# A change to a kernel

A Trainium2 kernel in raw Bass. Each change is traced through the code before it is run; then its result is given, and at the end why.

## The inputs

From the reference program:

~~~python
D_MODEL = 1024
BATCH = 1
SEQ = 256
DEPTH = 2
GRID_W = 64
CTX_LEN = 256
HEAD_DIM = D_MODEL // 16
N_ATT_HEADS = 6
N_ATT_KV = 2
N_NA_HEADS = 4
N_RET_HEADS = 6
ATT_Q = N_ATT_HEADS * HEAD_DIM
ATT_KV = N_ATT_KV * HEAD_DIM
NA_W = N_NA_HEADS * HEAD_DIM
RET_W = N_RET_HEADS * HEAD_DIM
MIX_W = ATT_Q + NA_W + RET_W
IN_COLS = ATT_Q + 2 * ATT_KV + 3 * NA_W + 4 * RET_W
Q_BLOCK = 128
NA_WIN_ROWS = 8
NA_WIN_COLS = 16
RET_CHUNK = 128
ROPE_THETA = 10000.0
N_EXPERTS = 16
N_EXPERT_GROUPS = 4
TOP_GROUPS = 1
TOP_K = 2
D_EXPERT = 512
EPS = 1e-6
NEG_INF = -1e30
kernel_name = 'hybrid_diffusion_trunk'
_drawn_inputs = setup_inputs
def setup_inputs(seed: int = 0) -> dict:
    key = jax.random.key(seed)
    ks = jax.random.split(key, 21)
    nrm = jax.random.normal
    f = jnp.float32
    sd = D_MODEL ** -0.5
    decay_init = jnp.log(2.0 ** (5.0 + jnp.arange(N_RET_HEADS, dtype=f)) - 1.0)
    return {
        'x': nrm(ks[0], (BATCH, SEQ, D_MODEL), f),
        'c': nrm(ks[1], (BATCH, D_MODEL), f),
        'ctx': nrm(ks[2], (BATCH, CTX_LEN, D_MODEL), f),
        'c_ctx': nrm(ks[3], (D_MODEL,), f),
        'w_ada': nrm(ks[4], (DEPTH, D_MODEL, 6 * D_MODEL), f) * (0.5 * sd),
        'b_ada': 0.02 * nrm(ks[5], (DEPTH, 6 * D_MODEL), f),
        'norm1_g': 1.0 + 0.02 * nrm(ks[6], (DEPTH, D_MODEL), f),
        'norm2_g': 1.0 + 0.02 * nrm(ks[7], (DEPTH, D_MODEL), f),
        'w_in': nrm(ks[8], (DEPTH, D_MODEL, IN_COLS), f) * sd,
        'q_norm_g': 1.0 + 0.02 * nrm(ks[9], (DEPTH, HEAD_DIM), f),
        'k_norm_g': 1.0 + 0.02 * nrm(ks[10], (DEPTH, HEAD_DIM), f),
        'na_rpb': 0.1 * nrm(ks[11], (DEPTH, N_NA_HEADS, 2 * NA_WIN_ROWS - 1, 2 * NA_WIN_COLS - 1), f),
        'ret_decay': decay_init[None, None, :] + 0.05 * nrm(ks[12], (DEPTH, 2, N_RET_HEADS), f),
        'mix_g': 1.0 + 0.02 * nrm(ks[13], (DEPTH, MIX_W), f),
        'w_out': nrm(ks[14], (DEPTH, MIX_W, D_MODEL), f) * MIX_W ** -0.5,
        'w_router': nrm(ks[15], (D_MODEL, N_EXPERTS), f) * sd,
        'b_router': 0.01 * nrm(ks[16], (N_EXPERTS,), f),
        'w_exp1': nrm(ks[17], (DEPTH, N_EXPERTS, D_MODEL, D_EXPERT), f) * sd,
        'w_exp3': nrm(ks[18], (DEPTH, N_EXPERTS, D_MODEL, D_EXPERT), f) * sd,
        'w_exp2': nrm(ks[19], (DEPTH, N_EXPERTS, D_EXPERT, D_MODEL), f) * D_EXPERT ** -0.5,
        'final_g': 1.0 + 0.02 * nrm(ks[20], (D_MODEL,), f),
    }
def setup_inputs(seed=0):
    import zlib
    import numpy as np
    out = dict(_drawn_inputs(seed))
    spreads = {}
    factors = {'q_norm_g': 8.0, 'k_norm_g': 8.0, 'na_rpb': 2.988, 'mix_g': 2.745, 'final_g': 2.939}
    for name, (base, spread) in spreads.items():
        noise = np.random.default_rng([zlib.crc32(name.encode()), seed]).standard_normal(out[name].shape)
        drawn = base * np.exp(spread * noise) if base else spread * noise
        out[name] = __import__('jax').numpy.asarray(drawn.astype(out[name].dtype))
    for name, factor in factors.items():
        out[name] = (out[name] * factor).astype(out[name].dtype)
    return out
~~~

## The kernel

This version passes the check below. Parts that the changes do not touch are left out, as marked.

~~~python
from contextlib import ExitStack
import numpy as np
import concourse.bass as bass
from concourse import mybir
F32 = mybir.dt.float32
I32 = mybir.dt.int32
U32 = mybir.dt.uint32
ALU = mybir.AluOpType
ACT = mybir.ActivationFunctionType
X_AXIS = mybir.AxisListType.X
P = 128
D = 1024
DEPTH = 2
# ... lines 14 to 16 left out
NT = (SEQ + CTX) // P
LT = SEQ // P
HD = 64
GRID_W = 64
IN_COLS = 2944
# ... lines 22 to 26 left out
HALF = 512
# ... lines 28 to 33 left out
SLOT_T = [N_EXP + n for n in OV_MAX]
RING = 6
N_ADA, N_WIN, N_WOUT, N_MOE = 12, 6, 2, 3 * N_EXP
ADA_START = range(0, 4)
ADA_NORM = range(4, 6)
# ... lines 39 to 45 left out
STREAM = [("ada", ADA_START), ("ada", ADA_NORM), ("win", 0), ("ada", ADA_RET), ("ada", ADA_MERGE[0]), ("wout", 0),
# ... lines 47 to 49 left out
for _kind, _what in STREAM:
    if _kind == "ada":
        for _job in _what:
            _ada_first[_job] = _b
            _b += 1
    else:
# ... lines 56 to 62 stand in the diff
    return min(HALF, IN_COLS - n * HALF)
def needed(l, t, n):
    width = win_cols(n)
    if t < q_tiles(l):
        return [(0, width)]
    out = []
    for a, b in ((A_K, N_Q), (N_K, R_Q), (R_K, R_G)):
        a, b = max(a - n * HALF, 0), min(b - n * HALF, width)
# ... lines 71 to 76 left out
ROWS_BEFORE = {}
_n = 0
for _l in range(DEPTH):
    for _what, _count in (("norm1", NT), ("merge", q_tiles(_l)), ("norm2", q_tiles(_l))):
        ROWS_BEFORE[_l, _what] = _n
        _n += _count
PAIRS = {
    "A": [(A_Q + 128 * i, True) for i in range(3)] + [(A_K, False)],
# ... lines 85 to 87 left out
PAIR_SLOT = {"A": 0, "N": 4, "R": 0}
PAIR_FIRST = {"A": 0, "N": 4, "R": 8}
N_PAIRS = 14
def units(l):
    out = []
    for h in range(6):
        for t in range(q_tiles(l)):
            out.append(dict(q=h % 3, base=64 * (h // 3), k=3, v=A_V + 64 * (h // 3), o=A_Q + 64 * h, t=t, bias=None))
    for h in range(4):
        for t in range(q_tiles(l)):
# ... lines 98 to 106 left out
def ret_jobs(l):
    jobs = [((0, 1), 0, "near"), ((2, 3), 0, "far")]
    return jobs + ([((2, 3), 256, "near")] if l < DEPTH - 1 else [])
# ... lines 110 to 153 left out
def trunk(nc, g, out):
    mod_d = nc.dram_tensor("mod_scratch", [DEPTH, 2, 6 * D], F32).ap()
    rpb_d = nc.dram_tensor("rpb_scratch", [DEPTH * 4 * 15, 128], F32).ap()
    near_d = nc.dram_tensor("bias_scratch", [DEPTH * 4 * 15, GRID_W, GRID_W], F32).ap()
    h2_d = [nc.dram_tensor(f"h2_scratch{l}", [q_tiles(l) * P, D], F32).ap() for l in range(DEPTH)]
    slot_d = [nc.dram_tensor(f"slot_token_scratch{l}", [P * SLOT_T[l], 1], U32).ap() for l in range(DEPTH)]
    y_d = [nc.dram_tensor(f"y_scratch{l}", [P * SLOT_T[l], D], F32).ap() for l in range(DEPTH)]
    with ExitStack() as ctx:
        def sb(name, shape, dt=F32):
            return ctx.enter_context(nc.sbuf_tensor("sb_" + name, shape, dt))
        def sem(name):
            return ctx.enter_context(nc.semaphore(name))
        X = sb("x", [P, NT, D])
        T = sb("transposed", [P, 8, NT * P])
        Z = sb("z", [P, NT * IN_COLS])
# ... lines 169 to 181 left out
        cols = sb("norm_cols", [P, 5, KD])
# ... lines 183 to 188 left out
        rw = sb("route_w", [P, NT, 2])
# ... lines 190 to 192 left out
        z = Z[:].rearrange("p (t c) -> p t c", t=NT)
# ... lines 194 to 202 left out
        ps = ctx.enter_context(nc.psum_tensor("ps", [P, 8, HALF], F32))
        w_full = [sem(f"w_full{i}") for i in range(RING)]
        w_used = sem("w_used")
        in_c, in_x, in_tables, in_const, in_decay = sem("in_c"), sem("in_x"), sem("in_tables"), sem("in_const"), sem("in_decay")
# ... lines 207 to 219 stand in the diff
        fin_in, res_out = sem("fin_in"), sem("res_out")
        dve_step, act_step = sem("dve_step"), sem("act_step")
        pad_zero, eps_set = sem("pad_zero"), sem("eps_set")
        silu_c, decay_u, decay_ready = sem("silu_c"), sem("decay_u"), sem("decay_ready")
        ada_mm, ada_ev = sem("ada_mm"), sem("ada_ev")
        row_sq, row_std, row_ready = sem("row_sq"), sem("row_std"), sem("row_ready")
        rowT_mm, rowT_act, rowT_dve = sem("rowT_mm"), sem("rowT_act"), sem("rowT_dve")
        proj_mm, proj_act, proj_dve = sem("proj_mm"), sem("proj_act"), sem("proj_dve")
# ... lines 228 to 241 left out
        ov_pe = [sem(f"ov_pe{l}") for l in range(DEPTH)]
        ov_act = [sem(f"ov_act{l}") for l in range(DEPTH)]
        ov_dve = [sem(f"ov_dve{l}") for l in range(DEPTH)]
        comb_mul, moe_x, fin_ready = sem("comb_mul"), sem("moe_x"), sem("fin_ready")
# ... lines 246 to 252 stand in the diff
            return MOE0[l] + (m if e == 0 else 3 * e - 1 + 2 * m)
        xg = [Z[:, 1024 * i:1024 * (i + 1)] for i in range(2)]
        xgT = [Z[:, 2048 + 1024 * i:3072 + 1024 * i].rearrange("p (k t) -> p k t", k=KD) for i in range(2)]
        s1 = Z[:, 4096:4608]
# ... lines 257 to 263 stand in the diff
            eng.wait_ge(slots_ready, l + 1)
            n_ov = eng.value_load(ovinfo[0:1, 0:1], min_val=0, max_val=OV_MAX[0])
            with eng.If(n_ov > 0):
                ready()
# ... lines 268 to 275 left out
        def _(sp):
            def load(b, dst, src):
                if b >= RING:
                    sp.wait_ge(w_used, b - RING + 1)
                sp.dma_start(dst, src).then_inc(full(b)[0], 16)
            def slot(b):
                return ring[:, b % RING, :]
            def ada(jobs):
                for job in jobs:
                    b, l, n = ADA_BLOCK[job], job // N_ADA, job % N_ADA
                    load(b, slot(b).rearrange("p (k c) -> p k c", k=KD),
                         g["w_ada"][l].rearrange("(p k) c -> p k c", k=KD)[:, :, n * HALF:(n + 1) * HALF])
# ... lines 288 to 291 left out
            sp.dma_start(c_raw[:, 0, :], g["c"].rearrange("o (p k) -> p (o k)", k=KD)).then_inc(in_c, 16)
            sp.dma_start(c_raw[:, 1, :], g["c_ctx"].rearrange("(p k) -> p k", k=KD)).then_inc(in_c, 16)
            ada(ADA_START)
            ada(ADA_NORM)
            for l in range(DEPTH):
                for n in range(N_WIN):
# ... lines 298 to 304 stand in the diff
                if l == 0:
                    ada(ADA_RET)
                ada(ADA_MERGE[l])
                for n in range(N_WOUT):
                    b = WOUT0[l] + n
                    load(b, slot(b).rearrange("p (k c) -> p k c", k=KD),
                         g["w_out"][l].rearrange("(p k) c -> p k c", k=KD)[:, :, n * HALF:(n + 1) * HALF])
# ... lines 312 to 315 left out
                def turn(e, b0, off):
                    for m, src in enumerate((w13(g["w_exp1"], l, e), w2(l, e - 1), w13(g["w_exp3"], l, e))):
                        b = b0 + m
                        sp.wait_ge(w_used, off + b - RING + 1)
                        sp.dma_start(slot(b), src).then_inc(full(b)[0], 16)
                turn(1, moe_block(l, 1, 0), 0)
                turn(2, moe_block(l, 2, 0), 0)
                with sp.Fori(0, (N_EXP - 4) // 2) as i:
# ... lines 324 to 328 left out
                def ov_tile(t, n_ov):
                    eid = sp.value_load(ovinfo[0:1, 1 + t:2 + t], min_val=0, max_val=N_EXP - 1)
                    for m, src in enumerate((w13(g["w_exp1"], l, eid), w13(g["w_exp3"], l, eid), w2(l, eid))):
                        sp.dma_start(ring[:, m, :], src).then_inc(ov_w_in[l], 16)
                    sp.wait_ge(ov_pe[l], 4 * t + 4)
                    sp.nop()
                overflow(sp, l, ov_tile, lambda: sp.wait_ge(w_used, MOE0[l] + N_MOE))
# ... lines 336 to 338 left out
        def _(pe):
            mm, tp = nc.tensor.matmul, nc.tensor.transpose
            def ada(jobs, bank0=0):
                for job in jobs:
                    b = ADA_BLOCK[job]
                    if job >= 2:
                        pe.wait_ge(ada_ev, job - 1)
# ... lines 346 to 350 left out
            def rows_transposed(n):
                pe.wait_ge(row_ready, n + 1)
                if n >= 2:
                    pe.wait_ge(rowT_act, n - 1)
                    pe.wait_ge(rowT_dve, n - 1)
                src = rowbuf[:, n % 2, :].rearrange("p (c k) -> p k c", k=KD)
                for half in range(2):
                    for q in range(4):
                        last = tp(ps[:, 2 + 2 * (n % 2) + half, q * P:(q + 1) * P], src[:, 4 * half + q, :], ident)
                    last.then_inc(rowT_mm, 1)
            def projection(l):
                first = ROWS_BEFORE[l, "norm1"]
                rows_transposed(first)
                rows_transposed(first + 1)
                pe.wait_ge(ada_ev, (ADA_COMBINE if l else ADA_NORM)[-1] + 1)
                for i, (n, t) in enumerate(PROJ[l]):
                    job, b = PROJ_BEFORE[l] + i, WIN0[l] + n
                    if i < NT:
                        pe.wait_ge(rowT_act, first + t + 1)
                        pe.wait_ge(rowT_dve, first + t + 1)
# ... lines 371 to 373 left out
                    w = ring[:, b % RING, 0:KD * win_cols(n)].rearrange("p (k c) -> p k c", k=KD)
                    bank = ps[:, PROJ_BANKS[job % 4], :]
                    for lo, hi in needed(l, t, n):
                        for k in range(KD):
# ... lines 378 to 385 stand in the diff
            def pairs(l, group):
                for i, (c0, is_q) in enumerate(PAIRS[group]):
                    job = l * N_PAIRS + PAIR_FIRST[group] + i
                    if job >= 4:
                        pe.wait_ge(pair_act if job % 2 == 0 else pair_dve, (job - 4) // 2 + 1)
                    for t in range(q_tiles(l) if is_q else NT):
# ... lines 392 to 397 left out
            def attention(l):
# ... lines 399 to 415 left out
                def probs_transposed(i):
# ... lines 417 to 420 left out
                    for c in range(len(u["keys"])):
                        last = tp(ps[:, 2 + n % 2, c * P:(c + 1) * P],
                                  R2[:, 0, (n % 2) * HALF + c * P:(n % 2) * HALF + (c + 1) * P], ident)
                    last.then_inc(pT_mm, 1)
                def output(i):
# ... lines 426 to 429 left out
                    for c, kt in enumerate(u["keys"]):
                        last = mm(ps[:, 4 + n % 2, 0:HD], R2[:, 1, (n % 2) * HALF + c * P:(n % 2) * HALF + (c + 1) * P],
# ... lines 432 to 442 left out
            def retention(l):
                jobs, nj = ret_jobs(l), len(ret_jobs(l))
                def scores(r):
                    base, pair = HD * (r % 2), r // 2
                    for j, (keys, q0, _) in enumerate(jobs):
# ... lines 448 to 455 left out
                def output(r):
# ... lines 457 to 460 left out
                    for t in range(q_tiles(l)):
                        use = (0, 1) if t < LT else (2,)
                        parts = [(j, kk, kt) for j in use for kk, kt in enumerate(jobs[j][0])]
                        for x, (j, kk, kt) in enumerate(parts):
                            job = RJ_BEFORE[l] + r * nj + j
                            at = (1 - kk) * 256 + (t % LT) * P
                            w = R2[:, (job % 4) // 2, (job % 2) * HALF + at:(job % 2) * HALF + at + P]
# ... lines 468 to 492 left out
            def router(l):
                n = ROWS_BEFORE[l, "norm2"] + q_tiles(l)
                pe.wait_ge(rowT_act, n)
                pe.wait_ge(rowT_dve, n)
                pe.wait_ge(x_upd, 2 * (NT * l + q_tiles(l)))
                for t in range(q_tiles(l)):
# ... lines 499 to 502 left out
            def ranks(l):
                nq = q_tiles(l)
# ... lines 505 to 517 left out
            def moe(l):
# ... lines 519 to 546 left out
                def y(e, i):
# ... lines 548 to 553 left out
                    for half in range(2):
                        for k in range(KF):
                            last = mm(ps[:, 2 + half, :], actT[e % 2][:, k, :],
                                      ring[:, b % RING, k * D + half * HALF:k * D + (half + 1) * HALF],
# ... lines 558 to 578 left out
            def ov_tile(l):
                def tile(t, _):
# ... lines 581 to 598 left out
                    for half in range(2):
                        for k in range(KF):
                            last = mm(ps[:, 2 + half, :], actT[0][:, k, :],
                                      ring[:, 2, k * D + half * HALF:k * D + (half + 1) * HALF],
# ... lines 603 to 609 left out
            ada(ADA_START)
            ada(ADA_NORM)
            pe.wait_ge(in_tables, 16)
            for l in range(DEPTH):
                nq = q_tiles(l)
# ... lines 615 to 621 left out
                pairs(l, "A")
                pairs(l, "N")
                pairs_moved(l, "A")
# ... lines 625 to 631 left out
                if l == 0:
                    pe.wait_ge(ada_ev, ADA_RET[-1] + 1)
                for t in range(2):
                    rows_transposed(ROWS_BEFORE[l, "merge"] + t)
                for t in range(nq):
                    out_projection(l, t)
                    if t + 2 < nq:
                        rows_transposed(ROWS_BEFORE[l, "merge"] + t + 2)
                    if nq > 2 and t == 2:
                        rows_transposed(ROWS_BEFORE[l, "norm2"])
                pe.wait_ge(wout_mm, 2 * (NT * l + nq))
                pe.sem_inc(w_used, N_WOUT)
                for t in range(1 if nq > 2 else 0, nq):
                    rows_transposed(ROWS_BEFORE[l, "norm2"] + t)
# ... lines 646 to 649 left out
                pe.wait_ge(ada_ev, ADA_SLOTS[l][-1] + 1)
# ... lines 651 to 653 left out
        for l in range(DEPTH):
            for what in ("norm1", "norm2"):
                norm_tiles[l, what] = len(norm_tiles)
        NORMS_BEFORE = {(0, "norm1"): 0, (0, "norm2"): NT, (1, "norm1"): NT + q_tiles(0),
                        (1, "norm2"): 2 * NT + q_tiles(0), "final": 2 * NT + q_tiles(0) + q_tiles(1)}
        def h2_stored(n, parity):
            return 16 * sum(m % 2 == parity for l in range(DEPTH)
                            for m in range(ROWS_BEFORE[l, "norm2"], ROWS_BEFORE[l, "norm2"] + q_tiles(l)) if m < n)
        @block.scalar
        def _(act):
            A = nc.scalar.activation
            step = [0]
            def square_sqrt(x, dst, k):
                A(dst, x, ACT.Square, accum_out=ss[:, k:k + 1]).then_inc(row_sq, 1)
                act.wait_ge(row_sq, k + 1)
                A(rstd[:, k:k + 1], ss[:, k:k + 1], ACT.Sqrt, bias=eps[:], scale=1.0 / D).then_inc(row_std, 1)
            def norm_stat(l, what, t):
                n, k = ROWS_BEFORE[l, what] + t, NORMS_BEFORE[l, what] + t
                if what == "norm2":
                    act.wait_ge(x_upd, 2 * (NT * l + t + 1))
                elif l:
                    act.wait_ge(moe_x, sum(q_tiles(m) for m in range(l - 1)) + t + 1)
                if n >= 2:
                    act.wait_ge(rowT_mm, 2 * (n - 1))
                if h2_stored(n, n % 2):
                    act.wait_ge(h2_out[n % 2], h2_stored(n, n % 2))
                square_sqrt(X[:, t, :], rowbuf[:, n % 2, :], k)
            def rows_moved(n, t):
                act.wait_ge(rowT_mm, 2 * n + 1)
                A(T[:, 0:4, t * P:(t + 1) * P], ps[:, 2 + 2 * (n % 2), :].rearrange("p (k c) -> p k c", k=4),
                  ACT.Copy).then_inc(rowT_act, 1)
            def cols_moved(l, t):
                n, s = ROWS_BEFORE[l, "norm1"] + t, 2 * (t // LT)
                act.wait_ge(cols_ready, l + 1)
                act.wait_ge(rowT_mm, 2 * n + 1)
                for k in range(4):
                    last = A(T[:, k, t * P:(t + 1) * P], ps[:, 2 + 2 * (n % 2), k * P:(k + 1) * P], ACT.Identity,
                             bias=cols[:, s + 1, k:k + 1], scale=cols[:, s, k:k + 1])
                last.then_inc(rowT_act, 1)
# ... lines 693 to 702 stand in the diff
                us, before = UNITS[l], UNITS_BEFORE[l]
                def exponentials(i):
                    n, cols = before + i, P * len(us[i]["keys"])
                    act.wait_ge(max_ready, n + 1)
# ... lines 707 to 710 left out
                    A(R2[:, 0, (n % 2) * HALF:(n % 2) * HALF + cols], ps[:, SCORE_BANK[n % 3], 0:cols], ACT.Exp,
                      bias=soft[:, 0, n % 4:n % 4 + 1], accum_out=soft[:, 1, n % 4:n % 4 + 1]).then_inc(probs_ready, 1)
                def transposed_moved(i):
# ... lines 714 to 717 left out
                    A(R2[:, 1, (n % 2) * HALF:(n % 2) * HALF + cols], ps[:, 2 + n % 2, 0:cols],
                      ACT.Copy).then_inc(pT_ev, 1)
# ... lines 720 to 724 left out
            def retention(l):
                lag, ahead = const("lag"), const("ahead")
                def decays(r):
# ... lines 728 to 732 left out
                    A(near, ahead, ACT.Exp, scale=lg[:, 0, f:f + 1]).then_inc(decay_exp, 1)
                    A(far, lag, ACT.Exp, bias=lg[:, 2, f:f + 1], scale=lg[:, 0, f:f + 1]).then_inc(decay_exp, 1)
                    if r:
                        act.wait_ge(w_ready, head)
                    A(T[:, 6, 0:LAGS], behind, ACT.Exp, scale=lg[:, 1, b:b + 1]).then_inc(decay_exp, 1)
                    A(T[:, 7, 0:LAGS], lag, ACT.Exp, bias=lg[:, 2, b:b + 1], scale=lg[:, 1, b:b + 1]).then_inc(decay_exp, 1)
                def moved(r):
                    head, nq = l * N_RH + r, q_tiles(l)
                    act.wait_ge(ro_mm, head + 1)
                    A(z[:, 0:nq, R_Q + HD * r:R_Q + HD * (r + 1)],
                      ps[:, 7 - 2 * (head % 2), 0:nq * HD].rearrange("p (t d) -> p t d", d=HD),
                      ACT.Copy).then_inc(ro_ev, 1)
# ... lines 745 to 747 left out
                for r in range(N_RH):
                    if r + 2 < N_RH:
                        decays(r + 2)
                    if r == 0:
                        for t in range(q_tiles(l)):
                            last = A(z[:, t, R_G:], z[:, t, R_G:], ACT.Silu)
                        last.then_inc(silu_g, 1)
                    moved(r)
            def moe(l):
                def xT_moved(e, i):
                    n = l * N_EXP + e
                    act.wait_ge(xT_mm, i * 4 + (2 * n + 1))
                    A(xgT[e % 2][:, 0:4, :], ps[:, 4, :].rearrange("p (k c) -> p k c", k=4),
                      ACT.Copy).then_inc(xT_act, 1)
                def silu(e, i):
# ... lines 763 to 766 left out
                    A(s1, ps[:, 0, :], ACT.Silu).then_inc(silu_h, 1)
                def aT_moved(e, i):
                    n = l * N_EXP + e
                    act.wait_ge(aT_mm, i * 2 + (n + 1))
                    A(actT[e % 2], ps[:, 6, :].rearrange("p (k c) -> p k c", k=KF), ACT.Copy).then_inc(aT_ev, 1)
                def y_moved(e, i):
# ... lines 773 to 776 left out
                    A(ybuf[e % 2][:, 0:HALF], ps[:, 2, :], ACT.Copy).then_inc(y_act, 1)
# ... lines 778 to 794 left out
            def ov_tile(l):
                def tile(t, _):
                    act.wait_ge(ov_pe[l], 4 * t + 1)
                    A(xgT[0], ps[:, 4:6, :].rearrange("p b (k c) -> p (b k) c", k=4), ACT.Copy).then_inc(ov_act[l], 1)
                    act.wait_ge(ov_pe[l], 4 * t + 2)
                    A(s1, ps[:, 0, :], ACT.Silu).then_inc(ov_act[l], 1)
                    act.wait_ge(ov_pe[l], 4 * t + 3)
                    A(actT[0], ps[:, 6, :].rearrange("p (k c) -> p k c", k=KF), ACT.Copy).then_inc(ov_act[l], 1)
                    act.wait_ge(ov_pe[l], 4 * t + 4)
                    A(ybuf[0].rearrange("p (b c) -> p b c", b=2), ps[:, 2:4, :], ACT.Copy).then_inc(ov_act[l], 1)
# ... lines 805 to 812 stand in the diff
                src = g["x"][0, t * P:(t + 1) * P] if t < LT else g["ctx"][0, (t - LT) * P:(t - LT + 1) * P]
                act.dma_start(X[:, t, :], src).then_inc(in_x, 16)
            act.wait_ge(in_c, 32)
            A(c_col[:].rearrange("p k s -> p s k"), c_raw[:], ACT.Silu).then_inc(silu_c, 1)
            act.wait_ge(decay_u, 1)
            A(lgt[:, 0, :], lgt[:, 0, :], ACT.Exp, scale=-1.0).then_inc(decay_u, 1)
            act.wait_ge(in_x, 16 * NT)
            act.wait_ge(eps_set, 1)
            for l in range(DEPTH):
# ... lines 822 to 835 stand in the diff
                    if i == std_after:
                        act.wait_ge(qk_ss, NT * (l + 1))
                        A(hr[:, :, 0:8], hss[:, :, 0:8], ACT.Sqrt, bias=eps[:], scale=1.0 / HD).then_inc(qk_std, 1)
                    if job % 2 == 0:
                        act.wait_ge(proj_mm, job + 1)
                        for lo, hi in needed(l, t, n):
                            last = A(z[:, t, n * HALF + lo:n * HALF + hi], ps[:, PROJ_BANKS[job % 4], lo:hi], ACT.Copy)
                        last.then_inc(proj_act, 1)
                def pairs_moved(group):
                    for i, (_, is_q) in enumerate(PAIRS[group]):
                        job = l * N_PAIRS + PAIR_FIRST[group] + i
                        if job % 2 == 0:
                            cols = P * (nq if is_q else NT)
                            act.wait_ge(pair_mm, job + 1)
                            A(T[:, PAIR_SLOT[group] + i, 0:cols], ps[:, 2 + job % 4, 0:cols], ACT.Copy,
                              scale=HD ** -0.5 if group == "N" and is_q else 1.0).then_inc(pair_act, 1)
                pairs_moved("A")
# ... lines 853 to 856 left out
                merged = sum(q_tiles(m) for m in range(l))
                act.wait_ge(ro_ev, (l + 1) * N_RH)
                act.wait_ge(o_ev, UNITS_BEFORE[l] + len(UNITS[l]))
                def merge_squares(t):
                    sq = T[:, 2 * t:2 * t + 2, :].rearrange("p a b -> p (a b)")
                    for c0, d0, w in MERGED:
                        last = A(sq[:, d0:d0 + w], z[:, t, c0:c0 + w], ACT.Square)
                    last.then_inc(mg_sq, 1)
                merge_squares(0)
                for t in range(nq):
# ... lines 867 to 869 left out
                    A(hr[:, t, :], hss[:, t, :], ACT.Sqrt, bias=eps[:], scale=1.0 / HD).then_inc(mg_std, 1)
                for t in range(nq):
                    rows_moved(ROWS_BEFORE[l, "merge"] + t, t)
                norm_stat(l, "norm2", 0)
                norm_stat(l, "norm2", 1)
                norm(l, "norm2", nq)
                act.wait_ge(rt_max, l + 1)
                A(rtmp[:, 0:nq * N_EXP], rtmp[:, 0:nq * N_EXP], ACT.Exp).then_inc(rt_exp, 1)
                moe(l)
                overflow(act, l, ov_tile(l), lambda: act.wait_ge(y_out[1], 16 * (l + 1) * N_EXP // 2))
            for t in range(LT):
                combine(1, (t,))
            for t in range(LT):
                act.wait_ge(moe_x, q_tiles(0) + t + 1)
                square_sqrt(X[:, t, :], rowbuf[:, t, :], NORMS_BEFORE["final"] + t)
        @block.vector
        def _(dve):
# ... lines 887 to 901 left out
            def norm_row(l, what, t):
                n, k, s = ROWS_BEFORE[l, what] + t, NORMS_BEFORE[l, what] + t, t // LT
# ... lines 904 to 908 left out
            def norm_cols(l):
                dve.wait_ge(in_cols, 16 * 5 * (l + 1))
                V.scalar_tensor_tensor(out=cols[:, 0, :], in0=cols[:, 0, :], scalar=1.0, in1=cols[:, 4, :],
                                       op0=ALU.add, op1=ALU.mult)
                V.scalar_tensor_tensor(out=cols[:, 2, :], in0=cols[:, 2, :], scalar=1.0, in1=cols[:, 4, :],
                                       op0=ALU.add, op1=ALU.mult).then_inc(cols_ready, 1)
                dve.wait_ge(cols_ready, l + 1)
            def scaled_row(l, t):
                n, k = ROWS_BEFORE[l, "norm1"] + t, NORMS_BEFORE[l, "norm1"] + t
# ... lines 918 to 920 left out
            def cols_moved(l, t):
                n, s = ROWS_BEFORE[l, "norm1"] + t, 2 * (t // LT)
                dve.wait_ge(rowT_mm, 2 * n + 2)
                for k in range(4):
                    last = V.tensor_scalar(T[:, 4 + k, t * P:(t + 1) * P], ps[:, 3 + 2 * (n % 2), k * P:(k + 1) * P],
                                           cols[:, s, 4 + k:5 + k], cols[:, s + 1, 4 + k:5 + k], ALU.mult, ALU.add)
                last.then_inc(rowT_dve, 1)
            def rows_moved(n, t):
                dve.wait_ge(rowT_mm, 2 * n + 2)
                V.tensor_copy(T[:, 4:8, t * P:(t + 1) * P],
# ... lines 931 to 937 stand in the diff
                h0 = 0 if t < q_tiles(l) else 6
                sq = R2[:, 0, HD * h0:HALF]
                link(tt(sq, z[:, t, HD * h0:HALF], z[:, t, HD * h0:HALF], ALU.mult))
                V.tensor_reduce(hss[:, t, h0:8], heads(sq), X_AXIS, ALU.add).then_inc(qk_ss, 1)
                dve.wait_ge(qk_ss, NT * l + t + 1)
            def qk_norm(l, t):
                h0 = 0 if t < q_tiles(l) else 6
                v, normed = z[:, t, HD * h0:HALF], R2[:, 0, HD * h0:HALF]
# ... lines 946 to 952 left out
                if t < LT:
                    link(ins)
                    cos, sin = const("cos")[:, HD * t:HD * (t + 1)], const("sin")[:, HD * t:HD * (t + 1)]
                    by_cos, by_sin = R2[:, 0, 0:HALF], R2[:, 0, HALF:]
# ... lines 957 to 960 left out
                        link(tt(sv[:, :, :, j, :], zv[:, :, :, 1 - j, :],
                                sn[:, :, j, :].unsqueeze(1).to_broadcast([P, 8, 2, 16]), ALU.mult))
                    ins = tt(v, by_cos, by_sin, ALU.add)
                ins.then_inc(qk_ready, 1)
                dve.wait_ge(qk_ready, NT * l + t + 1)
            def projection(l):
                first = {n: next(i for i, (m, _) in enumerate(PROJ[l]) if m == n) for n in range(N_WIN)}
                for i, (n, t) in enumerate(PROJ[l]):
                    job = PROJ_BEFORE[l] + i
                    if i == first[2]:
                        dve.wait_ge(proj_act, (PROJ_BEFORE[l] + first[1] + 1) // 2)
                        for tile in range(NT):
                            qk_squares(l, tile)
                    if i == first[3]:
# ... lines 975 to 978 left out
                    if i == first[4]:
                        for tile in range(LT, NT):
                            qk_norm(l, tile)
                    if job % 2 == 1:
                        dve.wait_ge(proj_mm, job + 1)
                        for lo, hi in needed(l, t, n):
                            last = V.tensor_copy(z[:, t, n * HALF + lo:n * HALF + hi], ps[:, PROJ_BANKS[job % 4], lo:hi])
# ... lines 986 to 990 left out
            def pairs_moved(l, group):
                for i, (_, is_q) in enumerate(PAIRS[group]):
                    job = l * N_PAIRS + PAIR_FIRST[group] + i
                    if job % 2 == 1:
                        cols = P * (q_tiles(l) if is_q else NT)
# ... lines 996 to 1021 left out
            def retention(l):
                jobs, nj = ret_jobs(l), len(ret_jobs(l))
# ... lines 1024 to 1034 left out
                def weighted(r):
                    for j, (_, _, table) in enumerate(jobs):
# ... lines 1037 to 1041 left out
                        o = R2[:, (job % 4) // 2, (job % 2) * HALF:(job % 2 + 1) * HALF]
# ... lines 1043 to 1053 left out
            def merge_sums(l, t):
                n = sum(q_tiles(m) for m in range(l)) + t
# ... lines 1056 to 1058 left out
            def merge_row(l, t):
# ... lines 1060 to 1062 left out
                dve.wait_ge(mg_std, sum(q_tiles(m) for m in range(l)) + t + 1)
# ... lines 1064 to 1069 left out
            def x_update(l, t):
                for half in range(2):
                    job = 2 * (NT * l + t) + half
                    tmp, cols = R3[:, 1, half * HALF:(half + 1) * HALF], slice(half * HALF, (half + 1) * HALF)
# ... lines 1074 to 1077 left out
            def routing(l):
                nq = q_tiles(l)
# ... lines 1080 to 1132 left out
                link(tt(rw[:, 0:nq, 0], m1, s2, ALU.mult))
                tt(rw[:, 0:nq, 1], m2, s2, ALU.mult).then_inc(rt_sel, 1)
                return oh1, oh2, new, by, reduce
            def slot_numbers(l, oh1, oh2, new, by, reduce):
                nq = q_tiles(l)
# ... lines 1138 to 1177 left out
            def moe(l):
# ... lines 1179 to 1190 left out
                def y_moved(e, i):
# ... lines 1192 to 1195 left out
                    V.tensor_copy(ybuf[e % 2][:, HALF:], ps[:, 3, :]).then_inc(y_dve, 1)
# ... lines 1197 to 1214 left out
                    tt(act_sb, s1, ps[:, 1, :], ALU.mult).then_inc(ov_dve[l], 1)
                return tile
            def combine(l, tiles):
                done = sum(q_tiles(m) for m in range(l))
# ... lines 1219 to 1225 stand in the diff
            V.memset(R3[0:120, 0, 0:P], 0.0).then_inc(pad_zero, 1)
            V.memset(hss[:], 1.0).then_inc(pad_zero, 1)
            V.memset(eps[:], EPS).then_inc(eps_set, 1)
            nl = 2 * DEPTH * N_RH
# ... lines 1230 to 1246 left out
            ada_moved(ADA_START)
            for l in range(DEPTH):
                nq = q_tiles(l)
                n = ROWS_BEFORE[l, "norm1"]
                if l == 0:
                    ada_moved(ADA_NORM)
                    scaled_row(l, 0)
                    scaled_row(l, 1)
                    norm_cols(0)
                    dve.wait_ge(in_tables, 16)
# ... lines 1257 to 1272 stand in the diff
                V.tensor_scalar(behind, const("lag"), 0.0, None, ALU.min).then_inc(behind_ready, 1)
                pairs_moved(l, "A")
                pairs_moved(l, "N")
                attention(l)
# ... lines 1277 to 1289 left out
                ada_moved(ADA_MERGE[l])
                rows_moved(n, 0)
                rows_moved(n + 1, 1)
                for t in range(2, nq):
# ... lines 1294 to 1300 stand in the diff
                    x_update(l, 1)
                    rows_moved(n + 3, 3)
                norm_rows(l, nq // LT)
                norm_row(l, "norm2", 0)
# ... lines 1305 to 1308 left out
                for t in range(nq):
                    rows_moved(n2 + t, t)
# ... lines 1311 to 1318 left out
            combine(1, range(LT))
# ... lines 1320 to 1327 left out
        def _(pool):
            dma = pool.dma_start
            def bcast(ap, n=P):
                return ap.partition_broadcast(n)
            def brow(job):
                src = g["b_ada"][job // N_ADA, (job % N_ADA) * HALF:(job % N_ADA + 1) * HALF]
                dma(modrow(job), bcast(src, 2)).then_inc(in_brow[job % 2], 16)
            def modulation_out(jobs):
                for job in jobs:
# ... lines 1337 to 1343 stand in the diff
                def column(v):
                    return v.rearrange("(p k) -> p k", k=KD)
                for s in range(2):
                    dma(cols[:, 2 * s, :], column(mod_d[l, s, D:2 * D])).then_inc(in_cols, 16)
                    dma(cols[:, 2 * s + 1, :], column(mod_d[l, s, 0:D])).then_inc(in_cols, 16)
                dma(cols[:, 4, :], column(g["norm1_g"][l])).then_inc(in_cols, 16)
            def norm_rows(l, streams):
                for s in range(streams):
                    dma(rows[2 * s], bcast(mod_d[l, s, 4 * D:5 * D])).then_inc(in_rows, 16)
                    dma(rows[2 * s + 1], bcast(mod_d[l, s, 3 * D:4 * D])).then_inc(in_rows, 16)
                dma(rows[4], bcast(g["norm2_g"][l])).then_inc(in_rows, 16)
            def gates(l, k):
                for s in range(2):
                    dma(R1[:, s, :], bcast(mod_d[l, s, (3 * k + 2) * D:(3 * k + 3) * D])).then_inc(in_gate, 16)
            def bias(l):
                v = R3[:].rearrange("p a b -> p (a b)").rearrange("p (h t k c) -> p h t k c", h=4, t=2, c=GRID_W)
                for t in range(2):
                    for r in range(2):
                        for h in range(4):
# ... lines 1363 to 1379 stand in the diff
            pool.wait_ge(in_rpb, 16)
            dma(rpb_d, R3[0:120, 0, 0:P]).then_inc(rpb_out, 16)
            pool.wait_ge(in_const, 16 * N_CONST_LOADS)
            for l in range(DEPTH):
                dma(slot_d[l].rearrange("(p n) o -> p (n o)", n=SLOT_T[l]), ids[:, 0:SLOT_T[l]]).then_inc(slot_zero, 16)
            pool.wait_ge(rpb_out, 16)
            for l in range(DEPTH):
                src = bass.AP(rpb_d.tensor, l * 60 * P + 63, [[P, 60], [-1, GRID_W], [1, GRID_W]])
                dma(near_d[l * 60:(l + 1) * 60], src).then_inc(bias_spread, 16)
            for l in range(DEPTH):
                nq = q_tiles(l)
                pool.wait_ge(bias_spread, 32)
                bias(l)
                for t in range(OV_MAX[l]):
                    dma(y_d[l].rearrange("(p n) d -> p n d", n=SLOT_T[l])[:, N_EXP + t, :], g["zeros"]).then_inc(y_zero, 16)
                pool.wait_ge(score_mm, UNITS_BEFORE[l] + len(UNITS[l]))
                for job in ADA_MERGE[1] if l else ADA_RET[0:2]:
                    brow(job)
                dma(R3[:, 0, :], bcast(g["mix_g"][l])).then_inc(in_mix, 16)
                if l == 0:
                    modulation_out(ADA_RET)
                pool.wait_ge(rscore_w, RJ_BEFORE[l] + N_RH * len(ret_jobs(l)))
                gates(l, 0)
                modulation_out(ADA_MERGE[l])
                pool.wait_ge(row_ready, ROWS_BEFORE[l, "norm2"])
                norm_rows(l, nq // LT)
                for t in range(nq):
                    n = ROWS_BEFORE[l, "norm2"] + t
                    pool.wait_ge(row_ready, n + 1)
                    dma(h2_d[l][t * P:(t + 1) * P], rowbuf[:, n % 2, :]).then_inc(h2_out[n % 2], 16)
                for job in (ADA_ROUTE[0] if l == 0 else range(22, 24)):
                    brow(job)
# ... lines 1412 to 1416 left out
                modulation_out(ADA_ROUTE[l])
                pool.wait_ge(slots_ready, l + 1)
                pool.wait_ge(slot_zero, 32)
                for t in range(nq):
                    for k in range(2):
                        pool.indirect_dma_start(slot_d[l], bass.IndirectOffsetOnAxis(ap=slots[:, t, k:k + 1], axis=0),
                                                ids[:, SLOT_T[0] + t:SLOT_T[0] + t + 1], None).then_inc(slot_out, 16)
                modulation_out(ADA_SLOTS[l][0:1])
                pool.wait_ge(slot_out, 32 * (nq + (q_tiles(0) if l else 0)))
                dma(slot_tok[:, 0:SLOT_T[l]], slot_d[l].rearrange("(p n) o -> p (n o)", n=SLOT_T[l])).then_inc(slot_in, 16)
                modulation_out(ADA_SLOTS[l][1:2])
                pool.wait_ge(slot_in, 16 * (l + 1))
                def gather(n, dst, s):
                    pool.indirect_dma_start(dst, None, h2_d[l],
                                            bass.IndirectOffsetOnAxis(ap=slot_tok[:, n:n + 1], axis=0)).then_inc(s, 16)
                y_rows = y_d[l].rearrange("(p n) d -> p n d", n=SLOT_T[l])
                def y_store(e):
                    n = l * N_EXP + e
                    pool.wait_ge(y_act, n + 1)
                    pool.wait_ge(y_dve, n + 1)
                    dma(y_rows[:, e, :], ybuf[e % 2]).then_inc(y_out[e % 2], 16)
# ... lines 1438 to 1444 stand in the diff
                        pool.wait_ge(xT_mm, 2 * (l * N_EXP + e - 1))
                        gather(e, xg[e % 2], xg_in[e % 2])
                    if e >= 3:
# ... lines 1448 to 1452 left out
                pool.wait_ge(y_zero, 16 * sum(OV_MAX[:l + 1]))
                def ov_tile(t, _):
                    gather(N_EXP + t, xg[0], ov_xg_in[l])
                    pool.wait_ge(ov_act[l], 4 * t + 4)
                    dma(y_rows[:, N_EXP + t, :], ybuf[0]).then_inc(ov_y_out[l], 16)
# ... lines 1458 to 1473 stand in the diff
                    dma(R3[:, 0, :], bcast(g["final_g"])).then_inc(fin_in, 16)
            for t in range(LT):
                pool.wait_ge(fin_ready, t + 1)
                dma(out[0, t * P:(t + 1) * P], rowbuf[:, t, :]).then_inc(res_out, 16)
# ... lines 1478 to 1480 left out
_INS = ["x", "c", "ctx", "c_ctx", "w_ada", "b_ada", "norm1_g", "norm2_g", "w_in", "q_norm_g", "k_norm_g", "na_rpb",
# ... lines 1482 to 1494 left out
~~~

## The check

Each version is built for the chip and then run in the instruction-level simulator with its race detector on. The run must end, and the outputs must be finite and agree with the reference within bounds. A version can fail by a data race, a semaphore race, a deadlock, NaN or inf, wrong values, a read of memory that it has not written, or a refusal by the build. The simulator fills memory that was never written with NaN and refuses most reads of bytes that still belong to an earlier tile.

## Change 1, to the kernel above

~~~diff
--- before.py
+++ after.py
@@ -56,7 +56,8 @@
         {"win": WIN0, "wout": WOUT0, "moe": MOE0}[_kind][_what] = _b
         _b += {"win": N_WIN, "wout": N_WOUT, "moe": N_MOE}[_kind]
 ADA_BLOCK = tuple(_ada_first)
-ADA_RUNS = ((0, 6), (6, 14), (14, 21), (21, 22), (22, 24))
+N_FIRST = 6
+ADA_RUNS = ((6, 14), (14, 21), (21, 22), (22, 24))
 def q_tiles(l):
     return NT if l < DEPTH - 1 else LT
 def win_cols(n):
@@ -207,13 +208,14 @@
         in_rpb, rpb_out, bias_spread = sem("in_rpb"), sem("rpb_out"), sem("bias_spread")
         in_brow = [sem(f"in_brow{i}") for i in range(2)]
         mod_out = [sem(f"mod_out{i}") for i in range(2)]
+        in_brow_first, mod_out_first = sem("in_brow_first"), sem("mod_out_first")
         in_cols, cols_ready = sem("in_cols"), sem("cols_ready")
         in_rows, in_mix, in_gate, in_bias = sem("in_rows"), sem("in_mix"), sem("in_gate"), sem("in_bias")
         h2_out = [sem(f"h2_out{i}") for i in range(2)]
         y_zero, slot_zero, slot_out, slot_in = sem("y_zero"), sem("slot_zero"), sem("slot_out"), sem("slot_in")
         xg_in = [sem(f"xg_in{i}") for i in range(2)]
         y_out = [sem(f"y_out{i}") for i in range(2)]
-        yg_in = [sem(f"yg_in{i}") for i in range(2)]
+        yg_in = [sem(f"yg_in{i}") for i in range(NT)]
         ov_w_in = [sem(f"ov_w_in{l}") for l in range(DEPTH)]
         ov_xg_in = [sem(f"ov_xg_in{l}") for l in range(DEPTH)]
         ov_y_out = [sem(f"ov_y_out{l}") for l in range(DEPTH)]
@@ -246,7 +248,11 @@
         def full(b):
             return w_full[b % RING], 16 * (b // RING + 1)
         def modrow(job):
+            if job < N_FIRST:
+                return Z[0:2, job * HALF:(job + 1) * HALF]
             return R3[0:2, 1, (job % 2) * HALF:(job % 2 + 1) * HALF]
+        def row_uses(job):
+            return (job - N_FIRST) // 2 + 1
         def moe_block(l, e, m):
             if m == 2:
                 return MOE0[l] + 3 * e + (3 if e < N_EXP - 1 else 2)
@@ -257,7 +263,7 @@
         act_sb = Z[:, 4608:5120]
         actT = [Z[:, 5120 + HALF * i:5632 + HALF * i].rearrange("p (k t) -> p k t", k=KF) for i in range(2)]
         ybuf = [Z[:, 6144 + 1024 * i:7168 + 1024 * i] for i in range(2)]
-        yg = [Z[:, 5120 + 2048 * i:5120 + 2048 * (i + 1)].rearrange("p (k c) -> p k c", k=2) for i in range(2)]
+        yg = [Z[:, 2048 * i:2048 * (i + 1)].rearrange("p (k c) -> p k c", k=2) for i in range(NT)]
         rtmp = Z[:, 8192:8192 + 30 * 64 + 64]
         rows = [Z[:, 1024 * i:1024 * (i + 1)] for i in range(5)]
         def overflow(eng, l, tile, ready):
@@ -298,7 +304,7 @@
                     if l == 0 and n == 0:
                         sp.wait_ge(in_cols, 16 * 5)
                     if l and n == 1:
-                        sp.wait_ge(moe_x, 2)
+                        sp.wait_ge(yg_in[NT - 1], 32)
                     b, c = WIN0[l] + n, win_cols(n)
                     load(b, slot(b)[:, 0:KD * c].rearrange("p (k c) -> p k c", k=KD),
                          g["w_in"][l].rearrange("(p k) c -> p k c", k=KD)[:, :, n * HALF:n * HALF + c])
@@ -378,8 +384,8 @@
                             last = mm(bank[:, lo:hi], T[:, k, t * P:(t + 1) * P], w[:, k, lo:hi],
                                       start=(k == 0), stop=(k == KD - 1))
                     last.then_inc(proj_mm, 1)
-                    if i < NT - 2:
-                        rows_transposed(first + i + 2)
+                    if i in (1, 2):
+                        rows_transposed(first + i + 1)
                     if i + 1 == len(PROJ[l]) or PROJ[l][i + 1][0] != n:
                         pe.wait_ge(proj_mm, job + 1)
                         pe.sem_inc(w_used, 1)
@@ -693,10 +699,7 @@
             def norm(l, what, count):
                 n = ROWS_BEFORE[l, what]
                 for t in range(count):
-                    if what == "norm1":
-                        cols_moved(l, t)
-                    else:
-                        rows_moved(n + t, t)
+                    rows_moved(n + t, t)
                     if t + 2 < count:
                         norm_stat(l, what, t + 2)
             def attention(l):
@@ -805,8 +808,8 @@
                 return tile
             def combine(l, tiles):
                 for t in tiles:
-                    act.wait_ge(yg_in[t % 2], 32 * (sum(q_tiles(m) for m in range(l)) // 2 + t // 2 + 1))
-                    A(yg[t % 2][:, 0, :], yg[t % 2][:, 0, :], ACT.Copy, scale=rw[:, t, 0:1]).then_inc(comb_mul, 1)
+                    act.wait_ge(yg_in[t], 32 * (l + 1))
+                    A(yg[t][:, 0, :], yg[t][:, 0, :], ACT.Copy, scale=rw[:, t, 0:1]).then_inc(comb_mul, 1)
             act.dma_start(lg[:, 3, :], g["ret_decay"].rearrange("l s h -> (l s h)").partition_broadcast(P)).then_inc(in_decay, 16)
             act.dma_start(C[:], g["consts"]).then_inc(in_tables, 16)
             for t in range(NT):
@@ -822,14 +825,18 @@
                 nq = q_tiles(l)
                 if l:
                     combine(0, (0, 1))
-                    norm_stat(l, "norm1", 0)
+                norm_stat(l, "norm1", 0)
+                norm_stat(l, "norm1", 1)
+                cols_moved(l, 0)
+                if l:
                     combine(0, (2,))
-                    norm_stat(l, "norm1", 1)
+                norm_stat(l, "norm1", 2)
+                cols_moved(l, 1)
+                if l:
                     combine(0, (3,))
-                else:
-                    norm_stat(l, "norm1", 0)
-                    norm_stat(l, "norm1", 1)
-                norm(l, "norm1", NT)
+                norm_stat(l, "norm1", 3)
+                cols_moved(l, 2)
+                cols_moved(l, 3)
                 std_after = next(i for i, (n, _) in enumerate(PROJ[l]) if n == 2)
                 for i, (n, t) in enumerate(PROJ[l]):
                     job = PROJ_BEFORE[l] + i
@@ -931,7 +938,10 @@
                               ps[:, 3 + 2 * (n % 2), :].rearrange("p (k c) -> p k c", k=4)).then_inc(rowT_dve, 1)
             def ada_moved(jobs, bank0=0):
                 for job in jobs:
-                    dve.wait_ge(in_brow[job % 2], 16 * (job // 2 + 1))
+                    if job < N_FIRST:
+                        dve.wait_ge(in_brow_first, 16)
+                    else:
+                        dve.wait_ge(in_brow[job % 2], 16 * row_uses(job))
                     dve.wait_ge(w_used, ADA_BLOCK[job] + 1)
                     tt(modrow(job), ps[0:2, bank0 + job % 2, :], modrow(job), ALU.add).then_inc(ada_ev, 1)
             def qk_squares(l, t):
@@ -1219,7 +1229,7 @@
                 dve.wait_ge(in_gate, 32 * (2 * l + 2))
                 for t in tiles:
                     dve.wait_ge(comb_mul, done + t + 1)
-                    y0, y1 = yg[t % 2][:, 0, :], yg[t % 2][:, 1, :]
+                    y0, y1 = yg[t][:, 0, :], yg[t][:, 1, :]
                     link(V.scalar_tensor_tensor(out=y0, in0=y1, scalar=rw[:, t, 1:2], in1=y0, op0=ALU.mult, op1=ALU.add))
                     link(tt(y0, y0, R1[:, t // LT, :], ALU.mult))
                     tt(X[:, t, :], X[:, t, :], y0, ALU.add).then_inc(moe_x, 1)
@@ -1257,16 +1267,17 @@
                     dve.wait_ge(in_const, 16 * N_CONST_LOADS)
                     link(V.tensor_scalar(qk_gain[:, :, 0, :], qk_gain[:, :, 0, :], HD ** -0.5, None, ALU.mult))
                 else:
-                    combine(0, (0, 1))
+                    combine(0, (0,))
                     ada_moved(ADA_COMBINE)
                     norm_cols(1)
+                    combine(0, (1,))
                     scaled_row(l, 0)
-                    combine(0, (2,))
                     scaled_row(l, 1)
-                    combine(0, (3,))
                 for t in range(NT):
                     cols_moved(l, t)
                     if t + 2 < NT:
+                        if l:
+                            combine(0, (t + 2,))
                         scaled_row(l, t + 2)
                 projection(l)
                 bias(l)
@@ -1294,7 +1305,7 @@
                     merge_row(l, t)
                 dve.wait_ge(in_gate, 32 * (2 * l + 1))
                 for job in ADA_MERGE[l]:
-                    dve.wait_ge(mod_out[job % 2], 16 * (job // 2 + 1))
+                    dve.wait_ge(mod_out[job % 2], 16 * row_uses(job))
                 x_update(l, 0)
                 if nq > 2:
                     rows_moved(n + 2, 2)
@@ -1337,7 +1348,7 @@
                     pool.wait_ge(ada_ev, job + 1)
                     l, n = job // N_ADA, job % N_ADA
                     dma(mod_d[l, :, n * HALF:(n + 1) * HALF], modrow(job)).then_inc(mod_out[job % 2], 16)
-                    pool.wait_ge(mod_out[job % 2], 16 * (job // 2 + 1))
+                    pool.wait_ge(mod_out[job % 2], 16 * row_uses(job))
                     if any(first <= job and job + 2 < end for first, end in ADA_RUNS):
                         brow(job + 2)
             def norm_cols(l):
@@ -1363,17 +1374,20 @@
                             row = (l * 4 + h) * 15 + 7 - (2 * t + r)
                             dma(v[r * GRID_W:(r + 1) * GRID_W, h, t],
                                 near_d[row:row + 4].rearrange("k q c -> q k c")).then_inc(in_bias, 16)
-            brow(0)
-            brow(1)
+            dma(Z[0:2, 0:N_FIRST * HALF], bcast(g["b_ada"][0, 0:N_FIRST * HALF], 2)).then_inc(in_brow_first, 16)
             dma(ids[:], g["ids"]).then_inc(in_const, 16)
             dma(w_rt[:], g["w_router"].rearrange("(p k) e -> p k e", k=KD)).then_inc(in_const, 16)
             dma(b_rt[:], bcast(g["b_router"])).then_inc(in_const, 16)
             for l in range(DEPTH):
                 dma(qk_gain[:, l, 0, :], bcast(g["q_norm_g"][l])).then_inc(in_const, 16)
                 dma(qk_gain[:, l, 1, :], bcast(g["k_norm_g"][l])).then_inc(in_const, 16)
-            modulation_out(ADA_START)
-            norm_cols(0)
-            modulation_out(ADA_NORM)
+            for jobs in (ADA_START, ADA_NORM):
+                a, b = jobs[0] * HALF, (jobs[-1] + 1) * HALF
+                pool.wait_ge(ada_ev, jobs[-1] + 1)
+                dma(mod_d[0, :, a:b], Z[0:2, a:b]).then_inc(mod_out_first, 16)
+                pool.wait_ge(mod_out_first, 16 if jobs == ADA_START else 32)
+                if jobs == ADA_START:
+                    norm_cols(0)
             pool.wait_ge(row_ready, NT)
             pool.wait_ge(pad_zero, 1)
             dma(R3[0:120, 0, 48:79], g["na_rpb"].rearrange("l h r c -> (l h r) c")).then_inc(in_rpb, 16)
@@ -1438,7 +1452,9 @@
                 gather(0, xg[0], xg_in[0])
                 gather(1, xg[1], xg_in[1])
                 modulation_out(ADA_SLOTS[l][2:])
-                if l:
+                if l == 0:
+                    norm_cols(1)
+                else:
                     gates(1, 1)
                 for e in range(N_EXP):
                     if e >= 2:
@@ -1458,16 +1474,11 @@
                     pool.wait_ge(ov_y_out[l], 16 * (t + 1))
                     pool.nop()
                 overflow(pool, l, ov_tile, lambda: pool.nop())
-                done = sum(q_tiles(m) for m in range(l))
-                if l == 0:
-                    norm_cols(1)
                 for t in range(nq):
-                    if t >= 2:
-                        pool.wait_ge(moe_x, done + t - 1)
                     for k in range(2):
-                        pool.indirect_dma_start(yg[t % 2][:, k, :], None, y_d[l],
+                        pool.indirect_dma_start(yg[t][:, k, :], None, y_d[l],
                                                 bass.IndirectOffsetOnAxis(ap=slots[:, t, k:k + 1], axis=0)
-                                                ).then_inc(yg_in[t % 2], 16)
+                                                ).then_inc(yg_in[t], 16)
                 if l == 0:
                     modulation_out(ADA_COMBINE)
                 else:
~~~

### Trace

1. The diff, hunk by hunk.
- `ADA_RUNS` loses `(0, 6)`; `N_FIRST = 6`.
- New semaphores `in_brow_first`, `mod_out_first`; `yg_in` grows from 2 to NT = 4.
- `modrow(job)` for jobs 0 to 5 becomes `Z[0:2, job*512:(job+1)*512]`; `row_uses(job)` counts from job 6.
- `yg` becomes four buffers at Z columns 0 to 8191.
- SP's gate on layer 1's second w_in block becomes `yg_in[NT - 1] >= 32`.
- PE transposes rows first+2 and first+3 after projection jobs 1 and 2, formerly 0 and 1.
- ACT's norm1 is unrolled and its combines are interleaved; `norm` only moves rows.
- ACT and DVE `combine` use `yg[t]`.
- DVE `ada_moved` and the merge wait use the new counts; DVE's layer 1 order changes.
- Pool loads six bias rows with one DMA, stores `mod_d` with two, calls `norm_cols(1)` earlier, and gathers `yg` without the `moe_x` wait.

2. Counts of `row_uses`. Jobs 6 and 7 give 1, 8 and 9 give 2, 22 and 23 give 9. Jobs 0 to 5 no longer touch `in_brow` or `mod_out`: their bias comes on `in_brow_first` and their store on `mod_out_first`. From 6 on, each parity has one increment of 16 per job, so 16 · `row_uses` is the exact count. DVE's `in_brow_first >= 16` is met by the single bias DMA, which writes all of `Z[0:2, 0:3072]` before any `modrow` read.

3. Do the four `yg` buffers collide with live MoE data? `yg[0]` covers xg, `yg[1]` xgT, `yg[2]` s1, act_sb and actT, `yg[3]` both ybuf halves (6144 to 8191). `rtmp` starts at 8192, untouched. The gathers read `y_d`, so they have to follow the y stores, and each stored y depends on its xg, xgT, s1 and actT being consumed. The y_out waits after the expert loop fall in left-out lines; the old `yg` at 5120 to 9215 covered actT and ybuf too and rested on the same waits. Nothing printed shows a new hole.

4. Does layer 1's projection overwrite a `yg` still in use? ACT evacuates only after its `norm_stat(1, "norm1", 3)`, which waits `moe_x >= 4`, so all four combines are finished. DVE evacuates after its own four combines and after its row 3, which waits on `row_std` from that same stat 3 and so comes behind `moe_x >= 4`. Closed.

5. The layer 1 order, for a deadlock. ACT: combine 0, 1, stat 0 (moe_x 1), stat 1 (moe_x 2), cols_moved 0, combine 2, stat 2, cols_moved 1, combine 3, stat 3. DVE: combine 0, ADA_COMBINE, norm_cols, combine 1, rows 0 and 1, cols_moved 0, combine 2, row 2, cols_moved 1, combine 3, row 3. Stat 2 needs moe_x 3, given by DVE's combine 2 after cols_moved 0, which needs only PE's first transpose. comb_mul rises 1 to 4 in the order DVE asks for. No cycle appears.

6. PE's shift. If the first NT jobs are tiles 0 to 3 of block 0, job 2 needs row first+2, transposed after job 1, and job 3 needs first+3, transposed after job 2. Banks 2 to 5 keep their `rowT_act` and `rowT_dve` guards. Holds.

7. Earlier `norm_cols(1)`. It reads `mod_d[1, s, 0:2D]`, jobs 12 to 15. The runs (6,14) and (14,21), with `brow` issued for all of ADA_ROUTE[0], place 14 and 15 in ADA_ROUTE, whose `modulation_out` waits for each store. The old readers of `cols` were in layer 0's norm1, long before `slots_ready`. No fault found.

8. SP's new gate. `yg_in[3]` gets two increments of 16 in layer 0 and none in layer 1, since q_tiles(1) = 2. Pool's gathers no longer wait on DVE, so 32 arrives independently of SP's block.

9. Now the new home of the first modulation rows in Z. In layer 0 Z is also the projection's output, `z[:, t, c] = Z[:, 2944 t + c]`. The two stores read `Z[0:2, 0:2048]` (ADA_START) and `Z[0:2, 2048:3072]` (ADA_NORM). Who keeps the projection's evacuations behind those reads?

10. First store: Pool runs `pool.wait_ge(mod_out_first, 16 ...)` and then `norm_cols(0)`. DVE's norm_cols waits `in_cols` 80, and ACT's and DVE's column moves follow `cols_ready`. PE's projection needs those, so the read of columns 0 to 2047 precedes any evacuation. This half closes.

11. Second store: `pool.wait_ge(ada_ev, 6)`, then `dma(mod_d[0, :, 2048:3072], Z[0:2, 2048:3072]).then_inc(mod_out_first, 16)`, then Pool alone waits for 32. No other engine names `mod_out_first`. `in_cols` belongs to DMAs issued before this one; the Trainium skill's DMA page says that two DMAs through the same engine are not ordered, so the count of those earlier ones says nothing of this one.

12. Is there an indirect order? After its wait for 32, Pool goes on to `pool.wait_ge(row_ready, NT)` and the rpb load. Its next signals are in_rpb, rpb_out, slot_zero, bias_spread and in_bias; of these the compute engines meet in_bias, in DVE's `bias(l)`, printed after `projection(l)`. `in_const` and `in_tables` were issued before. SP's `in_cols` wait is covered in step 11. Lines 371 to 373 are left out, but no unchanged line can name the new semaphore, and what Pool raises besides in that interval is `y_zero`, for which Pool alone waits.

13. The opposing write. Block 0 of tile 1 goes to `z[:, 1, 0:512]` = Z columns 2944 to 3455, all partitions. The store reads partitions 0 and 1 of columns 2048 to 3071, so columns 2944 to 3071 are shared, on both partitions. With the order of step 6 this is job 1, odd, evacuated by DVE after `proj_mm`, which rests on ada_ev, row_ready, rowT and the weights. Blocks 4 and 5 of tile 0 (columns 2048 to 2943) overlap as well, though later.

14. Does time alone separate them? The store is issued at ada_ev 6 and the write comes after norms, transposes and a projection, so on most schedules the bytes are read before they change. That leaves values intact but gives no semaphore path from the DMA's completion to DVE.

15. Weighing: counts, `yg` placement, layer 1 order and the PE shift hold on the printed lines. The ADA_NORM store against layer 0's evacuation of tile 1 is an unordered read and write of the same SBUF bytes. It is met early, in layer 0, and the missing order exists on every schedule. The race detector is expected to report a data race there first.

Verdict before the run: it fails with a data race (chance of passing: 7 in 100).

### Result

The version failed with a data race.

~~~text
RaceCondition: Single-core race (core 0)
WRITE(sb_z) without proper synchronization with prior op READ(sb_z) that updates mod_out_first to 32, but this WRITE only waited on mod_out_first >= 16. The prior op is SDMA packets on SWDGE queue 0 (qPoolDynamic) engines 0,1 (#14 on engine 0).
Prior Instruction I-6953 :  PL DMACopy wait:S[ada_ev]>=6 out=[dt.float32@mod_scratch_set+2048:[[6144, 2], [1, 1024]]] in=[dt.float32@sb_z_set+2048:[[11776, 2], [1, 1024]]] queue=qPoolDynamic mode=Copy oob_is_err=True cce_op=AluOpType.bypass single_packet=False ant_dge_precooked=False  update:S[mod_out_first]+=16
Current Instruction I-5280 : DVE TensorCopy wait:S[proj_mm]>=2 out=[dt.float32@sb_z_set+2944:[[11776, 128], [1, 512]]] in=[dt.float32@ps_set+3584:[[4096, 128], [1, 512]]]  update:S[proj_dve]++1
~~~

## Trying a fix

Steps 9 to 15 already name this fault: I-6953 is the ADA_NORM store of step 11, which raises `mod_out_first` to 32, and I-5280 is the DVE copy of step 13, at `proj_mm` 2. DVE inherits only the 16 through `norm_cols(0)`. ACT's even jobs lack the same order, so both engines need 32.

~~~diff
--- before.py
+++ after.py
@@ -838,4 +838,6 @@
                 cols_moved(l, 2)
                 cols_moved(l, 3)
+                if l == 0:
+                    act.wait_ge(mod_out_first, 32)
                 std_after = next(i for i, (n, _) in enumerate(PROJ[l]) if n == 2)
                 for i, (n, t) in enumerate(PROJ[l]):
@@ -1280,4 +1282,6 @@
                             combine(0, (t + 2,))
                         scaled_row(l, t + 2)
+                if l == 0:
+                    dve.wait_ge(mod_out_first, 32)
                 projection(l)
                 bias(l)
~~~

Both evacuating engines now wait for the completion of both stores before their first copy into `z`. The two increments of 16 are separated by Pool's own wait, so 32 is exact. The second store needs only `ada_ev` 6, which DVE has given before the wait, so no cycle arises. What remains is a fault that this early one hid, in the `yg` gathers or layer 1's order, where left-out lines carry some waits. Chance of passing: 82 in 100.

The patched version passed the check.

The run confirms that the two waits clear the reported pair and that no further fault shows in the check; the patched version was not run on a chip. The patch cures the fault and keeps the whole change. The statement before the run that both engines need 32 goes too far. ACT's job 0, if it is tile 0, block 0, writes columns 0 to 511, which the first store's order already covered. If the left-out `PROJ` list takes the blocks in rising order, the only writes to columns 2048 to 3071 that can fall to ACT are blocks 4 and 5 of tile 0. These come after `act.wait_ge(qk_ss, NT * (l + 1))`, and DVE raises `qk_ss` inside `projection(l)`, after its own new wait for 32. The DVE wait then orders them too, and the ACT wait is one more than the fault needs. Neither wait was run alone.

## Why change 1 failed

The rule that decides the case comes from the Trainium skill's DMA page: a partial completion count does not show that a DMA's data movement is over, and an earlier DMA's count says nothing of a later one. Before the change the modulation rows lay in `R3`, so the stores to `mod_d` read no byte of Z that the projection writes.

On a chip the result could be wrong: a store that read late enough would write projection values into `mod_d` columns 2944 to 3071, part of a gate. This was not run.

The trace in hindsight. Step 11 decided it, by finding that Pool alone waits for 32; steps 12 and 13 closed the indirect path and placed the overlap. Step 3 leans on left-out y_out waits, step 6 on the left-out `PROJ` order, and step 7 on the left-out ADA_ROUTE and ADA_SLOTS lists. The message confirms job 1 as tile 1, block 0 on DVE. The patched version's pass supports the clearances of steps 3 to 8 in the simulator; step 14's remark on timing stays not run.

To carry over. When a staging buffer moves into memory that a later phase writes, check for every DMA that reads it that each engine's first write to the bytes it reads comes, directly or through a chain, after a wait that proves that DMA complete, such as one on its full completion count; a chain from an earlier store does not cover the last one.
